# Transformer block with modulated norms, window attention, gating unit and feed-forward

A Trainium2 kernel in raw Bass for eight cores, and a series of changes to it. Each change is traced through the code, then its result is given.

`build_nc` describes the work as operations of a `Plan`: each names an engine, a priority, a planned cost, the operations it must wait for (`after`), those it only follows in placement (`behind`), and the tiles it `takes` and `gives`. `arrange` places an operation once everything in its `after` and `behind` has been placed; an operation that takes a spot in `arena` or `psum` copies the operations that gave the spot back into its own `after`. `emit` writes one queue per engine and builds the waits from `after`, with compute semaphores stepping by 1 and DMA keys by 16. Each core runs 2048 tokens in four groups of 512 through norm and modulation, projections with rotation on DVE and `pool`, window attention with context, a gate, an output projection and a feed-forward part in 11 rounds.

## The inputs

The reference program's inputs, by name, type and shape, before any split over the cores:

~~~text
x: float32 [2, 8192, 1024]
c: float32 [2, 1024]
ctx: float32 [2, 256, 1024]
c_ctx: float32 [1024]
w_ada: float32 [1, 1024, 6144]
b_ada: float32 [1, 6144]
w_in: float32 [1, 1024, 3840]
attn_sink: float32 [1, 8]
gmlp_ln_g: float32 [1, 512]
gmlp_ln_b: float32 [1, 512]
w_spatial: float32 [1, 8, 128, 128]
b_spatial: float32 [1, 8, 128]
w_branch_a: float32 [1, 512, 1024]
w_branch_b: float32 [1, 512, 1024]
w_out: float32 [1, 1024, 1024]
ln1_g: float32 [1, 1024]
ln1_b: float32 [1, 1024]
w_ffn_in: float32 [1, 1024, 5632]
w_ffn_out: float32 [1, 2816, 1024]
ln2_g: float32 [1, 1024]
ln2_b: float32 [1, 1024]
~~~

## The kernel

This version passes the check below. Parts that the changes do not touch are left out, as marked.

~~~python
import numpy as np
from contextlib import ExitStack
import concourse.bass as bass
import concourse.mybir as mybir
from concourse.bass_utils import run_bass_kernel_spmd
F32 = mybir.dt.float32
BF16 = mybir.dt.bfloat16
AF = mybir.ActivationFunctionType
ALU = mybir.AluOpType
NCORES = 8
D = 1024
T = 2048
NT = 16
NTG = 4
TH = 2304
CTX = 256
FFH = 2816
NR = 11
NEARLY = 7
ALPHA = 2.0 ** 0.25
EPS = 1e-5
SEQ = 8192
EXPSET = ('exp',)
GELUSET = ('gelu',)
SILUSET = ('silu',)
TANHSET = ('exp', 'gelu', 'silu')
class Tile:
    def __init__(self, spots):
        self.spots = spots
        self.spot = None
        self.givers = 0
        self.left = 0
        self.gave = []
def flat(ops):
    out = []
    stack = [ops]
    while stack:
        a = stack.pop()
        if a is None:
            continue
        if isinstance(a, Op):
            out.append(a)
        else:
            stack.extend(a)
    return out
class Op:
    def __init__(self, eng, prio, cost, fn, after, behind, takes, gives, tab, key, nbytes):
        self.eng, self.prio, self.cost, self.fn = eng, prio, cost, fn
        self.takes, self.gives, self.tab, self.key, self.nbytes = takes, gives, tab, key, nbytes
        self.after = flat(after)
        self.behind = flat(behind)
        self.next = []
        self.open = 0
        self.done = None
        self.tick = None
        self.num = 0
        self.swap = 4.0
class Plan:
    ENG = ('pe', 'act', 'dve', 'pool', 'sp')
    LAG = {'pe': 0.24, 'act': 0.10, 'dve': 0.10, 'pool': 1.2, 'sp': 0.1}
    SLACK = {'pe': 0.12, 'act': 0.15, 'dve': 0.15, 'pool': 0.2, 'sp': 0.05}
    def __init__(self):
        self.ops = []
        self.q = {e: [] for e in self.ENG}
        self.seq = []
    def op(self, eng, prio, cost, fn, after=(), behind=(), takes=(), gives=(), tab=None):
        o = Op(eng, prio, cost, fn, after, behind, list(takes), list(gives), tab, None, 0)
        for t in o.gives:
            t.givers += 1
        o.num = len(self.ops)
        self.ops.append(o)
        return o
    def dma(self, eng, prio, kb, fn, key, after=(), behind=(), takes=(), gives=()):
        o = Op(eng, prio, 0.06 if eng == 'sp' else 0.9, fn, after, behind, list(takes), list(gives), None, key, kb * 1024)
        for t in o.gives:
            t.givers += 1
        o.num = len(self.ops)
        self.ops.append(o)
        return o
    def arrange(self):
        unit_free = {}
        unit_of = {}
        now = {e: 0.0 for e in self.ENG}
        ready = {e: [] for e in self.ENG}
        table = [None]
        flights = {'pool': [], 'sp': []}
        def share(now_):
            at = {'pool': 0, 'sp': 0}
            rest = {e: flights[e][0][1].nbytes if flights[e] else 0 for e in flights}
            t = 0.0
            while any(at[e] < len(flights[e]) for e in flights):
                live = [e for e in flights if at[e] < len(flights[e]) and flights[e][at[e]][0] <= t]
                coming = [flights[e][at[e]][0] for e in flights if at[e] < len(flights[e]) and flights[e][at[e]][0] > t]
                if not live:
                    t = min(coming)
                    continue
                rate = 320e3 if len(live) == 1 else 150e3
                step = min([rest[e] / rate for e in live] + [c - t for c in coming])
                t += step
                for e in live:
                    rest[e] -= step * rate
                    if rest[e] < 1.0:
                        o = flights[e][at[e]][1]
                        if o.done is None or o.done > now_:
                            o.done = t + 1.2
                        at[e] += 1
                        rest[e] = flights[e][at[e]][1].nbytes if at[e] < len(flights[e]) else 0
        for o in self.ops:
            o.open = len(o.after) + len(o.behind)
            for a in o.after + o.behind:
                a.next.append(o)
            for t in o.takes:
                t.left = t.givers
        for o in self.ops:
            if o.open == 0:
                ready[o.eng].append(o)
        def spot_for(t, busy):
            best = None
            for s in t.spots:
                if any(unit_of.get(u) is not None or u in busy for u in s):
                    continue
                at = max([unit_free.get(u, (0.0, ()))[0] for u in s])
                if best is None or at < best[0]:
                    best = (at, s)
            return best
        def estimate(o):
            at = now[o.eng]
            for a in o.after:
                at = max(at, a.done + (0.02 if a.eng == o.eng and a.key is None and o.eng == 'pe' else self.LAG[a.eng] if a.key is None else 0.1))
            busy = set()
            spots = []
            for t in o.takes:
                b = spot_for(t, busy)
                if b is None:
                    return None
                at = max(at, b[0])
                busy.update(b[1])
                spots.append(b[1])
            return at, spots
        left = len(self.ops)
        while left:
            best = None
            for e in self.ENG:
                cand = []
                for o in ready[e]:
                    r = estimate(o)
                    if r is None:
                        continue
                    at, spots = r
                    if o.tab is not None and table[0] not in o.tab:
                        at += o.swap
                    cand.append((at, o, spots))
                if not cand:
                    continue
                lo = min(c[0] for c in cand) + self.SLACK[e]
                c = min((c for c in cand if c[0] <= lo), key=lambda c: (c[1].prio, c[1].num))
                if best is None or c[0] < best[0]:
                    best = c
            if best is None:
                raise RuntimeError('stuck')
            at, o, spots = best
            e = o.eng
            if o.tab is not None and table[0] not in o.tab:
                at += 1.3 - o.swap
                table[0] = o.tab[0]
            ready[e].remove(o)
            for t, s in zip(o.takes, spots):
                t.spot = s
                for u in s:
                    for g in unit_free.get(u, (0.0, ()))[1]:
                        if g not in o.after:
                            o.after.append(g)
                    unit_of[u] = t
            now[e] = at + o.cost
            if o.key is not None:
                flights[e].append((at + (3.8 if e == 'pool' else 1.8), o))
                share(at)
            else:
                o.done = at + o.cost
            o.start = at
            for t in o.gives:
                t.left -= 1
                t.gave.append(o)
                if t.left == 0:
                    when = max(g.done + (self.LAG[g.eng] if g.key is None else 0.1) for g in t.gave)
                    for u in t.spot:
                        unit_of[u] = None
# ... lines 188 to 196 left out
    def emit(self, nc, es):
# ... lines 198 to 203 left out
        for e in self.ENG:
            for o in self.q[e]:
                if o.key is not None:
                    k = 'd_' + (o.key if isinstance(o.key, str) else o.key())
                    count[k] = count.get(k, 0) + 16
                    o.tick = (k, count[k])
# ... lines 210 to 213 left out
        sems = {k: es.enter_context(nc.semaphore(k)) for k in count}
        known = {e: {} for e in self.ENG}
        waits = {}
        for o in self.seq:
            k = known[o.eng]
            ws = []
            for a in sorted(o.after, key=lambda a: -a.done):
                if a.eng == o.eng == 'pe':
                    continue
# ... lines 223 to 239 left out
        for e in self.ENG:
            def body(engine, e=e):
                for o in self.q[e]:
                    for s, n in waits[o]:
                        engine.wait_ge(sems[s], n)
                    ins = o.fn(engine)
                    if o.tick is not None:
                        ins.then_inc(sems[o.tick[0]], 16 if o.key is not None else 1)
                if e == 'sp':
                    for k, n in sorted(final.items()):
                        engine.wait_ge(sems[k], n)
            reg[e](body)
def layout():
    L = {}
    at = 0
    def put(name, n):
        nonlocal at
        L[name] = at
        at += (n + 31) // 32 * 32
# ... lines 259 to 274 left out
def build_nc():
    nc = bass.Bass("TRN2", target_bir_lowering=False)
    es = ExitStack()
    P = Plan()
    L = layout()
    def din(name, shape):
        return nc.dram_tensor(name, list(shape), F32, kind="ExternalInput").ap()
# ... lines 282 to 303 left out
    out_d = nc.dram_tensor("out", [T, D], F32, kind="ExternalOutput").ap()
    arena = es.enter_context(nc.sbuf_tensor("arena", [128, 207 * 512], BF16))
    psum = es.enter_context(nc.psum_tensor("psum", [128, 4096], F32))
    def V(off, dt, *shape):
        n = int(np.prod(shape))
        a = arena[:, off // 2: off // 2 + n * (2 if dt == F32 else 1)]
        if dt == F32:
            a = a.bitcast(F32)
        if len(shape) == 2:
            a = a.rearrange('p (a b) -> p a b', a=shape[0])
        elif len(shape) == 3:
            a = a.rearrange('p (a b c) -> p a b c', a=shape[0], b=shape[1])
        return a
    def bank(t):
        b = t.spot[0][1]
        return psum[:, b * 512: b * 512 + 512 * len(t.spot)]
    def bankb(t):
        return bank(t).bitcast(BF16)
    def banks(*bs):
        return Tile([(('ps', b),) for b in bs])
    def pairs(*bs):
        return Tile([(('ps', b), ('ps', b + 1)) for b in bs])
    def slot(name, *ids):
        return Tile([((name, i),) for i in ids])
    def sid(t):
        return t.spot[0][1]
    U0 = L['u']
    KB = 1024
# ... lines 332 to 374 left out
    def act_cost(n, ptrs=0):
        return 0.19 + 0.093 * ptrs + n / 1200.0
    lane = {'pool': [], 'sp': []}
    def queue(eng, prio, kb, fn, key, after=(), takes=(), apart=False):
        o = P.dma(eng, prio, kb, fn, key, after=after, behind=[] if apart else lane[eng][-1:], takes=takes)
        if not apart:
            lane[eng].append(o)
        return o
    def load(eng, prio, kb, dst, src, key, **kw):
        if eng == 'pool':
            return queue('pool', prio, kb, lambda e: e.dma_start(out=dst, in_=src, max_dma_last_dim=4096), key, **kw)
        return queue('sp', prio, kb, lambda e: e.dma_start(out=dst, in_=src), key, **kw)
    ld_cvec = load('sp', 0.0, 8, cvec, cvec_d, 'cvec')
    ld_badac = load('sp', 0.1, 48, badac.rearrange('p a b c -> p (a b c)'), badac_d, 'badac')
    ms_nh = P.op('pool', 0.0, 0.2, lambda e: e.memset(neghalf, -0.5))
    ld_ident = load('pool', 0.01, 64, ident, ident_d, 'ident')
    plus_one = P.op('dve', 0.0, 0.2, lambda e: e.tensor_scalar(
        out=badac[:, 1:5:3], in0=badac[:, 1:5:3], scalar1=1.0, scalar2=None, op0=ALU.add), after=[ld_badac])
    op_sc = P.op('act', 0.0, 0.3, lambda e: e.activation(out=sc, in_=cvec, func=AF.Silu), after=[ld_cvec], tab=SILUSET)
    modc_ready = {}
    ada_last = []
    def ada(n, kinds, prio, spots, after=(), psb=(4, 5), apart=False):
        w = slot('a4', *spots)
        ld = queue('pool', prio, 1024, lambda e: e.dma_start(
            out=V(o_a4[sid(w)], BF16, 2048), in_=wada_d[n], max_dma_last_dim=4096), 'a4_%d' % n,
            after=after, takes=[w], apart=apart)
        ps = banks(*psb)
        def mm(e):
            wb = V(o_a4[sid(w)], BF16, 8, 256)
            b = bank(ps)
            for i in range(2):
                for k in range(8):
                    ins = e.matmul(b[:, 2 * i:2 * i + 2], lhsT=wb[:, k, i * 128:(i + 1) * 128], rhs=sc[:, k:16:8],
                                   start=(k == 0), stop=(k == 7))
            return ins
        m = P.op('pe', prio - 40, 0.6, mm, after=[ld, op_sc], takes=[ps], gives=[w])
        (ka, ca), (kb, cb) = kinds
        if ka == kb:
            pick = lambda v: v[:, ka, ca:ca + 2, :]
        else:
            pick = lambda v: v[:, ka:ka + 2, ca, :]
        modc_ready[kinds[0]] = modc_ready[kinds[1]] = P.op('dve', prio - 40, 0.2, lambda e: e.tensor_tensor(
            out=pick(modc), in0=bank(ps)[:, 0:4].rearrange('p (a b) -> p a b', a=2), in1=pick(badac), op=ALU.add),
            after=[m, plus_one], gives=[ps])
        ada_last.append(m)
        return ld
    mean_ready = {}
    def stat(prio, srcs, n, after, eps, halves=False):
        w = len(srcs)
        st = Tile([tuple(('st', i + x) for x in range(w)) for i in range(0, 12, w)])
        m = 6 * n // 512
        b = []
        for i, src in enumerate(srcs):
            def f(e, hs, i=i, src=src):
                for h in hs:
                    ins = e.bn_stats(out=stt[:, sid(st) + i, 6 * h:6 * h + 6], in_=src()[:, 512 * h:512 * h + 512])
                return ins
            if halves:
                a = []
                for h in range(2):
                    a.append(P.op('dve', prio, 0.66, lambda e, f=f, h=h: f(e, [h]), after=[after[i][h]], behind=a,
                                  takes=[st] if h == 0 else []))
            else:
# ... lines 438 to 447 left out
    def mean_of(st, i=0):
        return mv[:, sid(st) + i, 0:1]
    def rstd_of(st, i=0):
        return mv[:, sid(st) + i, 2:3]
    def minus_of(st, i=0):
        return mv[:, sid(st) + i, 3:4]
    def minus(st, prio, r, w=1):
        return P.op('dve', prio, 0.17, lambda e: e.scalar_tensor_tensor(
            out=mv[:, sid(st):sid(st) + w, 3], in0=mv[:, sid(st):sid(st) + w, 0], scalar=-1.0,
            in1=mv[:, sid(st):sid(st) + w, 2], op0=ALU.mult, op1=ALU.mult), after=[r])
    xn_of = {}
    xn_last = [None]
    t_h = {}
    def norm_pair(name, i0, srcs, prio, engs, after=(), room=(0, 1, 2, 3)):
        xs, xvs, lds = [], [], []
        for i in range(2):
            x = slot('xr', *room)
            lds.append(queue('sp', prio, 512, lambda e, x=x, i=i: e.dma_start(out=V(o_xr[sid(x)], F32, 1024), in_=srcs[i]),
                             'x_%s_%d' % (name, i0 + i), after=after, takes=[x]))
            xs.append(x)
            xvs.append(lambda x=x: V(o_xr[sid(x)], F32, 1024))
        r, st = stat(prio, xvs, 1024, [[ld] for ld in lds], EPS)
        m = minus(st, prio, r, 2) if 'act' in engs else None
        for i in range(2):
            xb = slot('xnb', 0, 1, 2, 3)
            xbv = lambda xb=xb: V(o_xnb[sid(xb)], BF16, 1024)
            order = [xn_last[0]]
            if engs[i] != 'act':
                n = P.op(engs[i], prio, 0.83 if engs[i] == 'dve' else 4.0, lambda e, i=i, xbv=xbv: e.tensor_scalar(
                    out=xbv(), in0=xvs[i](), scalar1=mean_of(st, i), scalar2=rstd_of(st, i), op0=ALU.subtract, op1=ALU.mult),
                    after=[r], behind=order, takes=[xb], gives=[xs[i], st])
            else:
                n = P.op('act', prio, 1.24, lambda e, i=i, xbv=xbv: e.activation(
                    out=xbv(), in_=xvs[i](), func=AF.Identity, scale=rstd_of(st, i), bias=minus_of(st, i)),
                    after=[m], behind=order, takes=[xb], gives=[xs[i], st])
            xn_of['%s_%d' % (name, i0 + i)] = (n, xb, [])
            xn_last[0] = n
        return lds
    def turn(names, prio, c2, put, psb=(4, 5)):
        ps = banks(*psb)
        def f(e):
            b = bankb(ps)
            for ci in range(2):
                for i, nm in enumerate(names):
                    xb = V(o_xnb[sid(xn_of[nm][1])], BF16, 1024)
                    c = 2 * c2 + ci
                    ins = e.transpose(b[:, ci * 512 + i * 128: ci * 512 + (i + 1) * 128], xb[:, c * 128:(c + 1) * 128], ident)
            return ins
        tr = P.op('pe', prio, 0.5, f, after=[xn_of[n][0] for n in names] + [ld_ident], takes=[ps],
                  gives=[xn_of[n][1] for n in names])
        for nm in names:
            xn_of[nm][2].append(tr)
        put(ps, tr)
    def modulate_out(e, eng, dst, src, ks, kb, c, which):
        if eng == 'act':
            return e.activation(out=dst, in_=src, func=AF.Identity, scale=modc[:, ks, c, which:which + 1],
                                bias=modc[:, kb, c, which:which + 1])
        return e.tensor_scalar(out=dst, in0=src, scalar1=modc[:, ks, c, which:which + 1],
                               scalar2=modc[:, kb, c, which:which + 1], op0=ALU.mult, op1=ALU.add)
    t_hal, t_hc = {}, {}
    tr_last = []
    alternate = lambda n: ['dve' if (c + 1) * n // 8 > c * n // 8 else 'act' for c in range(8)]
    HALEV = alternate(4)
    HEV = {1: alternate(4), 2: alternate(4), 3: alternate(4)}
    for i in (0, 2):
        norm_pair('0', i, [xh[(i + x + 1) * 128:(i + x + 2) * 128, :] for x in range(2)], 0.2 + i * 0.1, ('dve', 'dve'))
    raw0 = {}
    for c2 in range(4):
        def put0(ps, tr, c2=c2):
            for ci in range(2):
                c = 2 * c2 + ci
                raw0[c] = P.op('act', 1.0 + c * 0.1, 0.55, lambda e, ci=ci, c=c: e.activation(
                    out=hT[:, c, 0:512], in_=bankb(ps)[:, ci * 512:(ci + 1) * 512], func=AF.Copy), after=[tr], gives=[ps])
        turn(['0_%d' % i for i in range(4)], 1.0 + c2 * 0.1, c2, put0, (4, 5, 6, 7))
    ada_ld = []
    for c in range(8):
        ada_ld.append(ada(c, [(0, c), (1, c)], 0.5 + c, range(8), psb=(0, 1, 2, 3)))
        t_h[(0, c)] = P.op('dve', 1.5 + c, 0.41, lambda e, c=c: modulate_out(
            e, 'dve', hT[:, c, 0:512], hT[:, c, 0:512], 1, 0, c, 0), after=[raw0[c], modc_ready[(0, c)], modc_ready[(1, c)]])
    ld_wq = [load('pool', 11 + p, 512, wq[:, 2 * p:2 * p + 2].rearrange('p a b -> p (a b)'), wq_d[p], 'wq%d' % p) for p in range(4)]
    ld_wkv = [load('pool', 16 + 0.1 * p, 512, wkv[:, 4 * p:4 * p + 4].rearrange('p a b -> p (a b)'), wkv_d[p], 'wkv%d' % p) for p in range(2)]
    ld_wu = [load('pool', 18 + m, 512, wu[:, m].rearrange('p a b -> p (a b)'), wu_d[m], 'wu%d' % m) for m in range(4)]
    ms_v = P.op('pool', 5, 0.3, lambda e: e.memset(vaug[:, :, :, 64:66], 1.0))
    ms_vc = P.op('pool', 5, 0.2, lambda e: e.memset(vcaug[:, :, :, 64:66], 1.0))
    def norm_group(name, srcs, prio, after, engs=('act', 'act'), room=(0, 1, 2, 3)):
        lds = []
        for i in (0, 2):
            lds += norm_pair(name, i, srcs[i:i + 2], prio + 0.1 * i, engs, after, room)
        tds = []
        for i in range(4):
            n, xb, turned_by = xn_of['%s_%d' % (name, i)]
            if name != 'hal':
                dst = lambda i=i: hT[:, :, int(name) * 512 + i * 128: int(name) * 512 + (i + 1) * 128]
            else:
                dst = lambda i=i: (hal if i < 2 else hcT)[:, :, i % 2 * 128:(i % 2 + 1) * 128]
            td = P.dma('sp', prio + 0.5, 256, lambda e, xb=xb, dst=dst: e.dma_start_transpose(
                out=dst(), in_=V(o_xnb[sid(xb)], BF16, 1024)), lambda xb=xb: 'xnb%d' % sid(xb), after=[n], gives=[xb])
            tr_last.append(td)
            turned_by.append(td)
            tds.append(td)
        for c in range(8):
            need = [modc_ready[(kd, c)] for kd in (0, 1)]
            if name == 'hal':
                eng = HALEV[c]
                cost = 0.58 if eng == 'act' else 0.3
                t_hal[c] = P.op(eng, prio + 0.6, cost, lambda e, c=c, eng=eng: modulate_out(
                    e, eng, hal[:, c, :], hal[:, c, :], 1, 0, c, 0), after=tds[:2] + need)
                t_hc[c] = P.op(eng, prio + 0.6, cost, lambda e, c=c, eng=eng: modulate_out(
                    e, eng, hcT[:, c, :], hcT[:, c, :], 1, 0, c, 1), after=tds[2:] + need)
            else:
                g = int(name)
                eng = HEV[g][c]
                cost = 0.82 if eng == 'act' else 0.55
                t_h[(g, c)] = P.op(eng, prio + 0.6, cost, lambda e, c=c, eng=eng, g=g: modulate_out(
                    e, eng, hT[:, c, g * 512:(g + 1) * 512], hT[:, c, g * 512:(g + 1) * 512], 1, 0, c, 0),
                    after=tds + need)
        return lds
    norm_group('1', [xh[(5 + i) * 128:(6 + i) * 128, :] for i in range(4)], 20, [], ('dve', 'act'), (4, 5, 6, 0, 1, 2, 3))
    ld_rope = queue('sp', 14, 576, lambda e: e.dma_start(out=rope.rearrange('p a b -> p (a b)'), in_=rope_d), 'rope', after=[ada_ld[5]])
    ld_esink = load('sp', 17, 4, esink, esink_d, 'esink')
    op_esk = P.op('act', 60, 0.2, lambda e: e.activation(out=esk, in_=esink, func=AF.Exp), after=[ld_esink], tab=EXPSET)
    ld_identf = load('sp', 17, 64, identf, ident_d, 'identf')
    ld_gl = load('sp', 16.5, 512, V(U0 + 44 * KB, F32, 1024), gl_d, 'gl', after=[ld_wu[1]])
    norm_group('2', [xh[(9 + i) * 128:(10 + i) * 128, :] for i in range(4)], 29, [ld_wu[3]], ('act', 'act'))
    norm_group('hal', [xh[0:128, :], xh[17 * 128:18 * 128, :], ctxb[0:128, :], ctxb[128:256, :]], 30, [ld_wu[3]], ('act', 'act'))
    ld_bsbc = load('sp', 17, 256, bsbc, bsbc_d, 'bsbc')
    ld_wvb = queue('pool', 16, 2048, lambda e: e.dma_start(
        out=wvb.rearrange('p a b -> p (a b)'), in_=wvb_d, max_dma_last_dim=4096), 'wvb', after=[])
    ld_wst = load('pool', 22.1, 512, wst.rearrange('p a b -> p (a b)'), wst_d, 'wst')
    ld_masks = load('pool', 22, 256, masks.rearrange('p a b -> p (a b)'), masks_d, 'masks')
    ZPOOL = 0
    MASKPE = 0
    PU = (0, 1, 2, 3)
    t_q, t_k, t_gu, t_v, t_vc, t_vn = {}, {}, {}, {}, {}, {}
    wq_done, wkv_done, wu_done, wvb_done, rope_done = [], [], [], [], []
    gelus = {g: [] for g in range(NTG)}
    hal_done, rt_done, raw_done, gv_done = [], [], [], []
    qk_mm = []
    def rotate(prio, after, srcs, nt, heads, t0, step, gives, dst, wait):
        n = nt * heads * 64
        rt = slot('rt', 0, 1)
        def rot(h):
            v = V(o_mg + 4 * KB * sid(rt) + 2 * KB * h, F32, n)
            return v.rearrange('p (t x d) -> p t x d', t=nt, d=32)
        def table(h):
            v = rope[:, t0:t0 + step * (nt - 1) + 1:step, 32 * h:32 * h + 32]
            return v.unsqueeze(2).to_broadcast([128, nt, 2 * heads, 32])
        a = P.op('dve', prio - 40, n / 512.0 * 0.55 + 0.14, lambda e: e.tensor_tensor(
            out=rot(0), in0=srcs(), in1=table(0), op=ALU.mult), after=after + [ld_rope], takes=[rt])
        b = P.op('dve', prio - 40, n / 512.0 * 0.55 + 0.14, lambda e: e.tensor_tensor(
            out=rot(1), in0=srcs(), in1=table(1), op=ALU.mult), after=[a], gives=gives)
        rope_done.append(b)
        qr = slot('qr', 0, 1)
        res = lambda: V(o_sg + 6 * KB + KB * sid(qr), BF16, n).rearrange('p (x h d) -> p x h d', h=2, d=32)
        half = lambda v, h: v.rearrange('p t (x h) d -> p (t x) h d', h=2)[:, :, h]
        sums = []
        for h, op in ((0, ALU.subtract), (1, ALU.add)):
            sums.append(P.op('pool', prio - 40, n / 1024.0 * 1.3 + 0.2, lambda e, h=h, op=op: e.tensor_tensor(
                out=res()[:, :, h], in0=half(rot(0), h), in1=half(rot(1), 1 - h), op=op), after=[a, b], behind=list(sums),
                takes=[qr] if h == 0 else [], gives=[rt]))
        rt_done.extend(sums)
        td = P.dma('sp', prio - 40, n / 4, lambda e: e.dma_start_transpose(out=dst, in_=V(o_sg + 6 * KB + KB * sid(qr), BF16, n)),
                   lambda: 'qr%d' % sid(qr), after=sums + [wait], gives=[qr])
        raw_done.append(td)
        return td
    def hg(g):
        return lambda k: hT[:, k, g * 512:(g + 1) * 512]
    def hneed(g):
        return [t_h[(g, c)] for c in range(8)]
    def kv_out(prio, ps, after, nt, t0, step, dst, ms):
        src = lambda: bank(ps)[:, 0:256 * nt].rearrange('p (t y) -> p t y', t=nt)
        tv = P.op('act', prio - 40, act_cost(128 * nt), lambda e: e.activation(
            out=vaug[:, t0:t0 + step * (nt - 1) + 1:step, :, 0:64],
            in_=src()[:, :, 128:256].rearrange('p t (a b) -> p t a b', a=2), func=AF.Copy), after=after + [ms], gives=[ps])
        tk = rotate(prio, after + [tv], lambda: src()[:, :, 0:128].rearrange('p t (x d) -> p t x d', d=32), nt, 2, t0, step, [ps], dst, None)
        for i in range(nt):
            t_v[t0 + step * i] = tv
        return tk
    def proj_qk(g, prio, busy=()):
        ps = pairs(4, 6) if g == 0 else pairs(0, 2)
        def f(e):
            for i in range(4):
                for k in range(8):
                    ins = e.matmul(bank(ps)[:, i * 256:(i + 1) * 256], lhsT=hT[:, k, (4 * g + i) * 128:(4 * g + i + 1) * 128],
                                   rhs=wkv[:, k], start=(k == 0), stop=(k == 7))
            return ins
        last = [P.op('pe', prio, 3.46, f, after=hneed(g) + ld_wkv, takes=[ps])]
        wkv_done.extend(last)
        qk_mm.append(last[0])
        t_k[g] = kv_out(prio, ps, last, 4, 4 * g + 1, 1, kT[:, 128 + g * 512: 640 + g * 512].rearrange('p (a b) -> p a b', a=4), ms_v)
        qs = [banks(*PU) for i in range(4)]
        mm = {}
        for p in range(4 if g == 0 else 1):
            ks = range(2 * p, 2 * p + 2) if g == 0 else range(8)
            for i in range(4):
                def f(e, i=i, ks=ks):
                    for k in ks:
                        ins = e.matmul(bank(qs[i]), lhsT=hT[:, k, (4 * g + i) * 128:(4 * g + i + 1) * 128],
                                       rhs=wq[:, k], start=(k == 0), stop=(k == 7))
                    return ins
                mm[i] = P.op('pe', prio + 0.5 + 0.5 * i, 0.217 * len(ks), f, after=[t_h[(g, k)] for k in ks] +
                             [ld_wq[k // 2] for k in ks] + [mm.get(i)], takes=[qs[i]] if p == 0 else [])
        for i in range(4):
            wq_done.append(mm[i])
            qk_mm.append(mm[i])
            t_q[4 * g + i] = rotate(prio + 0.5 + 0.5 * i, [mm[i]], lambda i=i: bank(qs[i]).rearrange('p (t x d) -> p t x d', t=1, d=32),
                                    1, 8, 4 * g + i + 1, 1, [qs[i]], qg[g][0][:, :, i * 128:(i + 1) * 128], busy)
    def proj_u(g, prio, busy=()):
        for m in range(4):
            pu = banks(*PU)
            def f(e, m=m, pu=pu):
                for k in range(8):
                    ins = e.matmul(bank(pu), lhsT=wu[:, m, k], rhs=hT[:, k, g * 512:(g + 1) * 512], start=(k == 0), stop=(k == 7))
                return ins
            mm = P.op('pe', prio + m, 1.73, f, after=hneed(g) + [ld_wu[m]], takes=[pu])
# ... lines 663 to 667 left out
    def proj_v(g, prio, busy=()):
        for i in range(4):
            j = 4 * g + i
            pb = banks(*PU)
            def f(e, j=j, pb=pb):
                for k in range(8):
                    ins = e.matmul(bank(pb), lhsT=hT[:, k, j * 128:(j + 1) * 128], rhs=wvb[:, k], start=(k == 0), stop=(k == 7))
                return ins
            mm = P.op('pe', prio + i, 1.73, f, after=hneed(g) + [ld_wvb], takes=[pb])
# ... lines 677 to 682 left out
            me = 'dve' if i % 2 == 0 else 'pool'
            if me == 'dve' or not ZPOOL:
                mi = minus(st, prio + i - 20, r)
                z = P.op('act', prio + i - 20, 0.82, lambda e, st=st, gvs=gvs: e.activation(
# ... lines 687 to 700 left out
    def fh(e):
        for i in range(2):
            for k in range(8):
                ins = e.matmul(bank(ph)[:, i * 256:(i + 1) * 256], lhsT=hal[:, k, i * 128:(i + 1) * 128], rhs=wkv[:, k],
                               start=(k == 0), stop=(k == 7))
        return ins
    mh = P.op('pe', 56, 1.73, fh, after=list(t_hal.values()) + ld_wkv, takes=[ph])
    kh = kv_out(56, ph, [mh], 2, 0, 17, kT.rearrange('p (a b) -> p a b', b=128)[:, 0:18:17], ms_v)
    pc = banks(*PU)
    def fkc(e):
        for k in range(8):
            ins = e.matmul(bank(pc)[:, 0:256], lhsT=wkv[:, k, 0:128], rhs=hcT[:, k, :], start=(k == 0), stop=(k == 7))
        return ins
    mc = P.op('pe', 57, 0.87, fkc, after=list(t_hc.values()) + ld_wkv, takes=[pc])
    t_kc = P.op('act', 57, act_cost(256), lambda e: e.activation(out=kcT, in_=bank(pc)[:, 0:256], func=AF.Copy), after=[mc], gives=[pc])
    pvc = banks(*PU)
    def fvc(e):
        for i in range(2):
            for k in range(8):
                ins = e.matmul(bank(pvc)[:, i * 128:(i + 1) * 128], lhsT=hcT[:, k, i * 128:(i + 1) * 128], rhs=wkv[:, k, 128:256],
                               start=(k == 0), stop=(k == 7))
        return ins
    mvc = P.op('pe', 59, 1.2, fvc, after=list(t_hc.values()) + ld_wkv, takes=[pvc])
    t_vc = P.op('act', 19, act_cost(256), lambda e: e.activation(
        out=vcaug[:, :, :, 0:64], in_=bank(pvc)[:, 0:256].rearrange('p (t a b) -> p t a b', t=2, a=2), func=AF.Copy),
# ... lines 726 to 730 left out
    c1 = P.op('dve', 58, 0.5, lambda e: e.tensor_copy(out=gl2(0), in_=glb), after=[ld_gl], takes=[gh])
    c2 = P.op('dve', 58, 0.75, lambda e: e.tensor_tensor(out=gl2(1), in0=glb, in1=gl2(0), op=ALU.subtract), after=[c1])
    pg = banks(*PU)
    def fgl(e):
        for c in range(4):
            for gi in range(2):
                for h in range(2):
                    x = (2 * c + gi) * 64
                    ins = e.matmul(bank(pg)[gi * 64:(gi + 1) * 64, c * 128:(c + 1) * 128],
                                   lhsT=gl2(h)[:, x:x + 64], rhs=wst[:, 2 * c + gi, :], start=(h == 0), stop=(h == 1))
        return ins
    m1 = P.op('pe', 58, 0.7, fgl, after=[c1, c2, ld_wst, ld_bsbc], takes=[pg], gives=[gh])
    t_bs = P.op('dve', 58, 0.69, lambda e: e.tensor_tensor(out=bsbc, in0=bank(pg), in1=bsbc, op=ALU.add),
                after=[m1, ld_bsbc], gives=[pg])
    glb_done = [c2]
    shut = V(U0 + 46 * KB, BF16, 4, 128)
    t_shut = P.op('dve', 58.5, 0.4, lambda e: e.tensor_scalar(
        out=shut, in0=masks, scalar1=-1.0, scalar2=1e30, op0=ALU.add, op1=ALU.mult), after=[ld_masks, c2])
    shut_done = []
    proj_qk(1, 62)
    ld_x3 = norm_group('3', [xh[(13 + i) * 128:(14 + i) * 128, :] for i in range(4)], 64, [ld_wu[1]], ('act', 'act'), room=(7, 8, 0, 1, 2, 3))
    turned = [t_h[(g, c)] for g in (2, 3) for c in range(8)]
    for n in range(4):
        ada(8 + n, [(2, 2 * n), (2, 2 * n + 1)], 30 + n, (0, 1), after=[ld_x3[1]])
    def spread(kind, half, prio, psb, dst, after):
        ps = banks(*psb)
        def f(e):
            for i in range(4):
                c = half * 4 + i
                ins = e.matmul(bank(ps)[:, i * 128:(i + 1) * 128],
                               lhsT=modc[:, kind, c, 0:1].to_broadcast([128, 128]), rhs=identf, start=True, stop=True)
            return ins
        m = P.op('pe', prio, 1.0, f, after=[modc_ready[(kind, half * 4 + i)] for i in range(4)] + [ld_identf],
                 behind=after, takes=[ps])
        return P.op('dve', prio, 0.66, lambda e: e.tensor_copy(out=dst[:, half * 512:(half + 1) * 512], in_=bank(ps)),
                    after=[m, after], gives=[ps])
# ... lines 767 to 821 left out
                def f(e, sp=sp, ks=ks, kv=kv, mi=mi if j < MASKPE else None):
                    b = bank(sp)
                    for i, x in enumerate(kv):
                        ins = e.matmul(b[:, i * 512:(i + 1) * 512], lhsT=ks[x * 64:(x + 1) * 64, :],
                                       rhs=qv[x * 64:(x + 1) * 64, :, jt * 128:(jt + 1) * 128], start=True, stop=mi is None)
                        if mi is not None:
                            ins = e.matmul(b[:, i * 512:(i + 1) * 512], lhsT=ident,
                                           rhs=shut[:, mi:mi + 1, :].to_broadcast([128, 4, 128]), start=False, stop=True)
                    return ins
# ... lines 831 to 855 left out
            def f(e, kv=kv, ob=ob):
                b = bank(ob).rearrange('p (a b) -> p a b', a=4)
                for h in range(4):
                    for x, n in enumerate(pv_order):
                        kd, s = order[n]
                        pt = pt_of[n]
                        pv = V(o_pt[sid(pt)], BF16, 8, 128)
                        vs = vaug[:, j + s, kv, 0:65] if kd == 'w' else vcaug[:, s, kv, 0:65]
                        ins = e.matmul(b[:, h, 0:65], lhsT=pv[:, kv * 4 + h, :], rhs=vs, start=(x == 0), stop=(x == 4))
                return ins
# ... lines 866 to 882 left out
        def fg(e):
            for c in range(4):
                for gi in range(2):
                    ins = e.matmul(bank(gb)[gi * 64:(gi + 1) * 64, c * 128:(c + 1) * 128],
                                   lhsT=vn[:, j, (2 * c + gi) * 64:(2 * c + gi + 1) * 64], rhs=wst[:, 2 * c + gi, :], start=True, stop=True)
            return ins
# ... lines 889 to 927 left out
            def f(e, ps=ps, base=base):
                for k in range(8):
                    ins = e.matmul(bank(ps), lhsT=wc1[m][:, base + k], rhs=hT[:, k, g * 512:(g + 1) * 512],
                                   start=(k == 0), stop=(k == 7))
                return ins
# ... lines 933 to 943 left out
            def f(e, ps=ps, n=n):
                for k in range(4):
                    ins = e.matmul(bank(ps), lhsT=wc1[m][:, 4 * n + k], rhs=qg[g][n][:, k, :], start=(k == 0), stop=(k == 3))
                return ins
# ... lines 948 to 961 left out
    xb_last = []
    def residual(g, base, step, psb, tb, ld_ln):
        tiles = []
        for i in range(4):
# ... lines 966 to 973 left out
                def f(e, ps=ps, h=h, i=i):
                    for k in range(8):
                        ins = e.matmul(bank(ps), lhsT=mg[g][:, k, i * 128:(i + 1) * 128], rhs=woutb[:, k, h * 512:(h + 1) * 512],
                                       start=(k == 0), stop=(k == 7))
                    return ins
# ... lines 979 to 1013 left out
    MU, DU = (0, 1, 2, 3), (4, 5, 6, 7)
# ... lines 1015 to 1045 left out
    def weights(r, prio):
        s = r % 4
        w1v[r] = V(o_w1[s], BF16, 8, 512)
        w2v[r] = V(o_w2[s], BF16, 2, 1024)
        ld_w1[r] = load('pool', prio, 2048, w1v[r].rearrange('p a b -> p (a b)'), wff1_d[r], 'w1_%d' % r, after=w1_free[s])
        st = V(o_wo + 8 * KB * (r % 2), F32, 2, 1024)
        ld = load('sp', prio, 1024, st.rearrange('p a b -> p (a b)'), wff2_d[r], 'w2_%d' % r,
                  after=[stage_busy[r % 2] or wo_all])
        t_w2[r] = P.op('pool', prio + 1, 4.6, lambda e: e.tensor_tensor(
            out=w2v[r], in0=st, in1=g2bc.unsqueeze(1).to_broadcast([128, 2, 1024]), op=ALU.mult),
            after=[ld, t_g2, w2_free[s]])
        stage_busy[r % 2] = t_w2[r]
# ... lines 1058 to 1060 left out
    gu_mm, dn_mm = {}, {}
    def gu(r, fi, t0, nt, prio, dst, after):
        pg, pu = banks(*MU), banks(*MU)
        n = 128 * nt
        h2 = lambda k: hT[:, k, t0 * 128:t0 * 128 + n]
        need = [t_h2[(t // 4, t % 4 // 2, c)] for t in range(t0, t0 + nt, 2) for c in range(8)]
        def f(e, ps=None, lo=0):
            for k in range(8):
                ins = e.matmul(bank(ps)[:, 0:n], lhsT=w1v[r][:, k, lo:lo + 128], rhs=h2(k), start=(k == 0), stop=(k == 7))
            return ins
# ... lines 1071 to 1088 left out
            def f(e, ps=ps, h=h):
                n = 0
                for r in rounds:
                    for fi in range(2):
                        ins = e.matmul(bank(ps), lhsT=actv[(r, fi, t)],
                                       rhs=w2v[r][:, fi, h * 512:(h + 1) * 512], start=(n == 0), stop=(n == 2 * len(rounds) - 1))
                        n += 1
                return ins
# ... lines 1097 to 1153 left out
    base = 600.0 + 50 * NEARLY
    def late_gu(t0, nt, prio, step):
        for n, r in enumerate(late):
            for fi in range(2):
                lo = t0 % 4 * 128
                gu(r, fi, t0, nt, prio + step * (2 * n + fi), buf[t0 // 4 % 2][:, n, fi, lo:lo + 128 * nt], bfree[t0 // 4 % 2])
    def late_dn(t0, nt, prio, step):
        done = []
        for t in range(t0, t0 + nt):
            dn(late, t, prio + step * (t - t0))
            final(t, prio + step * (t - t0))
            done += dn_mm[(late[0], t)]
        bfree[t0 // 4 % 2] = done
# ... lines 1167 to 1180 left out
def _rope_table(start):
    pos = np.arange(start - 128, start - 128 + TH)
    inv = 10000.0 ** (-np.arange(16, dtype=np.float64) / 16)
    ang = np.concatenate([(pos // 64)[:, None] * inv, (pos % 64)[:, None] * inv], 1)
    both = np.concatenate([np.cos(ang), np.sin(ang)], 1).astype(np.float32)
    return np.ascontiguousarray(both.reshape(18, 128, 64).transpose(1, 0, 2)).reshape(128, 18 * 64)
HEAD_ORDER = list(range(0, 16)) + list(range(32, 48)) + list(range(16, 32)) + list(range(48, 64))
# ... lines 1188 to 1197 left out
    def ktile(w):
        n = w.shape[1]
        return np.ascontiguousarray(w.reshape(8, 128, n).transpose(1, 0, 2)).reshape(128, 8 * n)
    def part(kind, cc):
        return w_ada[:, kind * 1024 + cc * 128: kind * 1024 + (cc + 1) * 128]
# ... lines 1203 to 1272 left out
_NC_CACHE = {}
def kernel(**inputs):
    in_maps = prep_inputs(inputs)
    if 'nc' not in _NC_CACHE:
        _NC_CACHE['nc'] = build_nc()
    nc = _NC_CACHE['nc']
    res = run_bass_kernel_spmd(nc, in_maps, core_ids=list(range(NCORES)))
    out = np.zeros((2, SEQ, D), np.float32)
    for core in range(NCORES):
        b = core // 4
        seg = core % 4
        out[b, seg * T:(seg + 1) * T] = res.results[core]["out"]
    return out
~~~

## The check

Each version is built for the chip and then run in the instruction-level simulator with its race detector on. The run must end, and the outputs must be finite and agree with the reference within bounds. A version can fail by a data race (a PSUM bank conflict among them), a semaphore race, a deadlock, NaN or inf, wrong values, a read of memory that it has not written, or a refusal by the build. The simulator fills memory that was never written with NaN and refuses most reads of bytes that still belong to an earlier tile.

## Change 1, to the kernel above

~~~diff
--- before.py
+++ after.py
@@ -533,6 +533,17 @@
         lds = []
         for i in (0, 2):
             lds += norm_pair(name, i, srcs[i:i + 2], prio + 0.1 * i, engs, after, room)
+        if name == '1':
+            for c2 in range(4):
+                def put(ps, tr, c2=c2):
+                    for ci in range(2):
+                        c = 2 * c2 + ci
+                        eng = HEV[1][2 * c2]
+                        t_h[(1, c)] = P.op(eng, prio + 0.6, 0.78 if eng == 'act' else 0.61, lambda e, ci=ci, c=c, eng=eng: modulate_out(
+                            e, eng, hT[:, c, 512:1024], bankb(ps)[:, ci * 512:(ci + 1) * 512], 1, 0, c, 0),
+                            after=[tr] + [modc_ready[(kd, c)] for kd in (0, 1)], gives=[ps])
+                turn(['1_%d' % i for i in range(4)], prio + 0.5, c2, put)
+            return lds
         tds = []
         for i in range(4):
             n, xb, turned_by = xn_of['%s_%d' % (name, i)]
~~~

For group '1', the change replaces the DMA transposes out of `xnb` by PE transposes through `turn`, and `modulate_out` then writes `hT` straight from PSUM. Two things are to be checked: whether the two reads of each `ps` bank never run on two engines at once, and whether every later writer of the `xnb` bytes is ordered after these transposes without an entry in `tr_last`.

`alternate(4)` gives `act` for even `c` and `dve` for odd `c`. The index `2 * c2` is 0, 2, 4 or 6, so all eight `modulate_out` operations of the group are placed on `act`. Each has `tr` in its `after`, and each has `gives=[ps]`, so `givers` of a bank is 2. The bank is released only when both are placed, and the next taker of bank 4 or 5 copies both into its `after`. No second engine reads the bank, and PE returns to it after both reads.

Each `turn` names the group's four `xnb` tiles in `gives`, and four calls make `givers` 4 per tile. Every transpose needs all four norms, so the group holds all four slots together. `behind=order` places the norms of group '2' after those of group '1'. Such a norm finds no slot until the fourth transpose is placed, and then has the four PE transposes in its `after`. The DMA transposes that later groups put in `tr_last` wait for such norms, so they lie behind the PE transposes too.

Verdict: it passes the check.

Result: the version passed the check.

## Change 2, to the kernel above

~~~diff
--- before.py
+++ after.py
@@ -524,8 +524,8 @@
         ada_ld.append(ada(c, [(0, c), (1, c)], 0.5 + c, range(8), psb=(0, 1, 2, 3)))
         t_h[(0, c)] = P.op('dve', 1.5 + c, 0.41, lambda e, c=c: modulate_out(
             e, 'dve', hT[:, c, 0:512], hT[:, c, 0:512], 1, 0, c, 0), after=[raw0[c], modc_ready[(0, c)], modc_ready[(1, c)]])
+    ld_wkv = [load('pool', 10 + 0.1 * p, 512, wkv[:, 4 * p:4 * p + 4].rearrange('p a b -> p (a b)'), wkv_d[p], 'wkv%d' % p) for p in range(2)]
     ld_wq = [load('pool', 11 + p, 512, wq[:, 2 * p:2 * p + 2].rearrange('p a b -> p (a b)'), wq_d[p], 'wq%d' % p) for p in range(4)]
-    ld_wkv = [load('pool', 16 + 0.1 * p, 512, wkv[:, 4 * p:4 * p + 4].rearrange('p a b -> p (a b)'), wkv_d[p], 'wkv%d' % p) for p in range(2)]
     ld_wu = [load('pool', 18 + m, 512, wu[:, m].rearrange('p a b -> p (a b)'), wu_d[m], 'wu%d' % m) for m in range(4)]
     ms_v = P.op('pool', 5, 0.3, lambda e: e.memset(vaug[:, :, :, 64:66], 1.0))
     ms_vc = P.op('pool', 5, 0.2, lambda e: e.memset(vcaug[:, :, :, 64:66], 1.0))
~~~

The change moves the two `wkv` loads ahead of the `wq` loads in the `pool` lane and lowers their priority numbers to 10 and 10.1. Two things are to be checked: whether the bytes of `wkv` hold nothing still in use when the earlier loads land, and whether each matmul on `wq` or `wkv` waits for its own loads rather than for their place in the lane.

`load` passes both `wkv` loads to `queue` with an empty `after` and no `takes`; only `behind` ties them to the lane, and `emit` builds waits from `after` alone. The four `ld_wq` loads they now precede have an empty `after` too, and the eight `ada` loads ahead take eight `a4` slots, each for the first time. At the old place and the new one, the write into `wkv` thus waits for nothing, and the move drops no wait. The kernel above is stated to pass with this unwaited write, and no earlier operation uses the 4 KB from `U0 + 16 * KB` where `wkv` lies, so the bytes hold nothing that an earlier operation still needs.

The loads have the keys `wkv0`, `wkv1` and `wq0` to `wq3`, each used once and counting to 16. The key matmuls are `after=hneed(g) + ld_wkv`, both halves of `k` 0 to 7, and `fh`, `fkc` and `fvc` list `ld_wkv` as well. A query matmul lists `ld_wq[k // 2]` for its own `ks`, in group 0 exactly load `p`. Each waits on its data's semaphore, so the place in the lane decides only time.

Verdict: it passes the check.

Result: the version passed the check.

## Change 3, to the kernel above

~~~diff
--- before.py
+++ after.py
@@ -603,7 +603,7 @@
         sums = []
         for h, op in ((0, ALU.subtract), (1, ALU.add)):
             sums.append(P.op('pool', prio - 40, n / 1024.0 * 1.3 + 0.2, lambda e, h=h, op=op: e.tensor_tensor(
-                out=res()[:, :, h], in0=half(rot(0), h), in1=half(rot(1), 1 - h), op=op), after=[a, b], behind=list(sums),
+                out=res()[:, :, h], in0=half(rot(0), h), in1=half(rot(1), 1 - h), op=op), after=[a, b],
                 takes=[qr] if h == 0 else [], gives=[rt]))
         rt_done.extend(sums)
         td = P.dma('sp', prio - 40, n / 4, lambda e: e.dma_start_transpose(out=dst, in_=V(o_sg + 6 * KB + KB * sid(qr), BF16, n)),
@@ -619,7 +619,7 @@
         tv = P.op('act', prio - 40, act_cost(128 * nt), lambda e: e.activation(
             out=vaug[:, t0:t0 + step * (nt - 1) + 1:step, :, 0:64],
             in_=src()[:, :, 128:256].rearrange('p t (a b) -> p t a b', a=2), func=AF.Copy), after=after + [ms], gives=[ps])
-        tk = rotate(prio, after + [tv], lambda: src()[:, :, 0:128].rearrange('p t (x d) -> p t x d', d=32), nt, 2, t0, step, [ps], dst, None)
+        tk = rotate(prio, after, lambda: src()[:, :, 0:128].rearrange('p t (x d) -> p t x d', d=32), nt, 2, t0, step, [ps], dst, None)
         for i in range(nt):
             t_v[t0 + step * i] = tv
         return tk
~~~

The change removes the `behind` order between the two `pool` sums in `rotate`, and drops `tv` from what `rotate` waits for in `kv_out`. Two things are to be checked: whether the `h == 1` sum writes its `qr` slot only after the `h == 0` sum has taken it, and whether the ACT and DVE reads of one `ps` bank never overlap.

`qr` has two slots, and only the `h == 0` sum has `takes=[qr]`, so only it receives the slot's earlier `td` in its `after`. Without `behind`, both sums become ready when `a` and `b` are placed. The first two rotations hold slots 0 and 1. The first one's sums release both its `td` and, through `rt`, the third rotation's `a`.

From there `a` and `b` cost 0.69 each, and with a lag of 0.10 after each `h == 1` can start after 1.58. The `td` needs at least 1.8 + 0.41 + 1.2 = 3.41 before `h == 0` may take slot 0. `SLACK` is 0.2, so `h == 1` is placed first, waiting for `a` and `b` only. `sid(qr)` resolves to slot 0 at emission, and `pool` overwrites bytes that the DMA is reading.

The banks hold a second fault: `a` and `tv` may read one bank together. It is met later, because group 0's query rotations need, of these two weights, only `ld_wq`, ahead of `ld_wkv` in the lane, and the key projection then still has 32 matmuls to run.

Verdict: it fails with a data race.

Result: the version failed with a data race.

~~~text
RaceCondition: Single-core race (core 0)
WRITE(arena) without proper synchronization with prior op READ(arena) that updates d_qr0 to 16, but this WRITE only waited on d_qr0 >= 0. The prior op is SDMA packets on HWDGE queue of SP (qSPDynamicHW) engines 0,1,2,3,4,5,6,7,8,9,10,11,12,13,14,15 (#17 on engine 0).
Prior Instruction I-9663 :  SP DmaTransposeAnt out=[dt.bfloat16@arena_set+20544:[[105984, 128], [512, 4], [1, 128]]] in=[dt.bfloat16@arena_set+98464:[[105984, 128], [1, 512]]] tile_src_rows=16 tile_src_cols=128  update:S[d_qr0]+=16
Current Instruction I-9213 :  PL TensorTensor out=[dt.bfloat16@arena_set+98496:[[105984, 128], [64, 8], [1, 32]]] in=[dt.float32@arena_set+45680:[[52992, 128], [64, 8], [1, 32]], dt.float32@arena_set+46160:[[52992, 128], [64, 8], [1, 32]]] op=AluOpType.add  update:S[s_pool]++1
~~~

## Change 4, to the kernel above

~~~diff
--- before.py
+++ after.py
@@ -603,7 +603,7 @@
         sums = []
         for h, op in ((0, ALU.subtract), (1, ALU.add)):
             sums.append(P.op('pool', prio - 40, n / 1024.0 * 1.3 + 0.2, lambda e, h=h, op=op: e.tensor_tensor(
-                out=res()[:, :, h], in0=half(rot(0), h), in1=half(rot(1), 1 - h), op=op), after=[a, b], behind=list(sums),
+                out=res()[:, :, h], in0=half(rot(0), h), in1=half(rot(1), 1 - h), op=op), after=[a, b],
                 takes=[qr] if h == 0 else [], gives=[rt]))
         rt_done.extend(sums)
         td = P.dma('sp', prio - 40, n / 4, lambda e: e.dma_start_transpose(out=dst, in_=V(o_sg + 6 * KB + KB * sid(qr), BF16, n)),
~~~

The change removes the `behind` order between the `h == 0` and `h == 1` sums that `rotate` places on `pool`. Two things are to be checked: whether the transposing DMA reads `qr`, and `rt` is given back, only after both sums have finished, and whether the `h == 1` sum always follows in the `pool` queue the `h == 0` sum that takes `qr`.

`td` is `after=sums + [wait]`, so it waits for both sums in whatever order they run. Both sums carry `gives=[rt]`, which makes two givers, and the next `a` on that `rt` slot waits for both. The first place holds.

Only `h == 0` has `takes=[qr]`; `h == 1` has an empty list and never receives the slot's earlier `td` in its `after`. Its safety rested on its place behind `h == 0` in the `pool` queue. Take the third rotation, with slots 0 and 1 used by the first two. The first rotation's sums release its `td` and, through `rt`, the third `a` at the same planned time. After that, `a` and `b` take 0.69 each with a lag of 0.10 after each, so `h == 1` fits at 1.58. `h == 0` must wait for the `td`, at least 1.8 + 0.41 + 1.2 = 3.41.

The `SLACK` of 0.2 excludes `h == 0`, and `h == 1` goes first with waits on DVE alone. At emission `sid(qr)` is 0, and the sum writes slot 0 under the transpose that reads it, with no wait on `d_qr0`.

Verdict: it fails with a data race.

Result: the version failed with a data race.

~~~text
RaceCondition: Single-core race (core 0)
WRITE(arena) without proper synchronization with prior op READ(arena) that updates d_qr0 to 16, but this WRITE only waited on d_qr0 >= 0. The prior op is SDMA packets on HWDGE queue of SP (qSPDynamicHW) engines 0,1,2,3,4,5,6,7,8,9,10,11,12,13,14,15 (#17 on engine 0).
Prior Instruction I-9657 :  SP DmaTransposeAnt out=[dt.bfloat16@arena_set+20544:[[105984, 128], [512, 4], [1, 128]]] in=[dt.bfloat16@arena_set+98464:[[105984, 128], [1, 512]]] tile_src_rows=16 tile_src_cols=128  update:S[d_qr0]+=16
Current Instruction I-9208 :  PL TensorTensor out=[dt.bfloat16@arena_set+98496:[[105984, 128], [64, 8], [1, 32]]] in=[dt.float32@arena_set+45680:[[52992, 128], [64, 8], [1, 32]], dt.float32@arena_set+46160:[[52992, 128], [64, 8], [1, 32]]] op=AluOpType.add  update:S[s_pool]++1
~~~
